# A change to a kernel

A Trainium2 kernel in raw Bass for eight cores. Each change is traced through the code before it is run; then its result is given, and at the end why.

## The inputs

From the reference program:

~~~python
D_MODEL = 2048
BATCH = 8
SEQ = 2048
DEPTH = 1
CHUNK = 64
SUB_CHUNK = 16
N_SUB = CHUNK // SUB_CHUNK
A_HEADS = 8
A_HEAD_DIM = 128
A_WIDTH = A_HEADS * A_HEAD_DIM
B_HEADS = 4
B_KEY_DIM = 128
B_VAL_DIM = 256
B_KEY_WIDTH = B_HEADS * B_KEY_DIM
B_VAL_WIDTH = B_HEADS * B_VAL_DIM
GK_RANK = 16
GATE_LOGIT_NORMALIZER = 16.0
IN_WIDTH = 4 * A_WIDTH + 2 * B_KEY_WIDTH + 2 * B_VAL_WIDTH + GK_RANK + 2 * D_MODEL
FFN_HIDDEN = -(-(8 * D_MODEL) // (3 * 256)) * 256
N_MOD = 6
EPS = 1e-6
kernel_name = "hgrn2_gla_parallel_hybrid_adaln"
def setup_inputs(seed: int = 0) -> dict:
    key = jax.random.key(seed)
    ks = jax.random.split(key, 20)
    D, L = D_MODEL, DEPTH
    def nrm(k, shape, s):
        return jax.random.normal(k, shape, jnp.float32) * s
    return {
        "x": nrm(ks[0], (BATCH, SEQ, D), 1.0),
        "c": nrm(ks[1], (BATCH, D), 1.0),
        "w_ada": nrm(ks[2], (L, D, N_MOD * D), 0.5 * D ** -0.5),
        "b_ada": nrm(ks[3], (L, N_MOD * D), 0.01),
        "norm1_w": 1.0 + nrm(ks[4], (L, D), 0.02),
        "w_in": nrm(ks[5], (L, D, IN_WIDTH), D ** -0.5),
        "w_gk2": nrm(ks[6], (L, GK_RANK, B_KEY_WIDTH), GK_RANK ** -0.5),
        "b_gk2": nrm(ks[7], (L, B_KEY_WIDTH), 0.01),
        "lb_param": nrm(ks[8], (L + 1, A_WIDTH), 0.5),
        "a_norm_w": 1.0 + nrm(ks[9], (L, A_HEAD_DIM), 0.02),
        "b_norm_w": 1.0 + nrm(ks[10], (L, B_VAL_DIM), 0.02),
        "w_up_a": nrm(ks[11], (L, A_WIDTH, D), A_WIDTH ** -0.5),
        "w_up_b": nrm(ks[12], (L, B_VAL_WIDTH, D), B_VAL_WIDTH ** -0.5),
        "w_o": nrm(ks[13], (L, D, D), D ** -0.5),
        "norm2_w": 1.0 + nrm(ks[14], (L, D), 0.02),
        "w_ffn_in": nrm(ks[15], (L, D, 2 * FFN_HIDDEN), D ** -0.5),
        "w_ffn_out": nrm(ks[16], (L, FFN_HIDDEN, D), FFN_HIDDEN ** -0.5),
        "final_norm_w": 1.0 + nrm(ks[17], (D,), 0.02),
    }
~~~

## The kernel

This version passes the check below. Parts that the changes do not touch are left out, as marked.

~~~python
import numpy as np
import concourse.bass as bass
import concourse.mybir as mybir
from concourse.bass_utils import run_bass_kernel_spmd
from contextlib import ExitStack
F32 = mybir.dt.float32
BF16 = mybir.dt.bfloat16
AF = mybir.ActivationFunctionType
ALU = mybir.AluOpType
D = 2048
T = 2048
ST = 1024
NST = T // ST
EPS = 1e-6
KB = 1024
NSLOT = 7
SM_BADA = 0
SM_N1 = 96
# ... lines 19 to 26 left out
NSM = 183
HEADS = [('B', 0), ('A', 0), ('A', 1), ('B', 1), ('A', 2), ('A', 3), ('B', 2), ('A', 4), ('A', 5), ('B', 3), ('A', 6), ('A', 7)]
NSTEP = {'A': 8, 'B': 12, 'C': 8}
TAIL = {
    'A': [['T1'], ['A0', 'KV0'], ['A1'], ['O00', 'KV1'], ['N0'], ['O10'], ['N1'], []],
# ... lines 32 to 37 stand in the diff
        self.h = h
        self.name = name
        self.n = 0
        self.marks = {}
    def up(self, key=None, by=1):
        self.n += by
        if key is not None:
            self.marks[key] = self.n
        return by
    def at(self, key):
        return self.marks.get(key, 1) if Count.counting else self.marks[key]
# ... lines 49 to 52 left out
        self.at = {}
class NoIns:
    def then_inc(self, sem, by=1):
        return self
class NoEngine:
    def wait_ge(self, sem, value):
        return None
    def matmul(self, *a, **k):
        return NoIns()
    def transpose(self, *a, **k):
        return NoIns()
    def activation(self, *a, **k):
        return NoIns()
    def tensor_tensor(self, *a, **k):
        return NoIns()
    def tensor_scalar(self, *a, **k):
        return NoIns()
    def scalar_tensor_tensor(self, *a, **k):
        return NoIns()
# ... lines 72 to 77 left out
    def dma_start(self, *a, **k):
        return NoIns()
def build_nc():
# ... lines 81 to 88 left out
    w_in_d = din("w_in_l", [88, 128, 2048])
# ... lines 90 to 96 left out
    es = ExitStack()
    with es:
# ... lines 99 to 102 left out
        PBb = es.enter_context(nc.psum_tensor("PB", [128, 4096], F32))
# ... lines 104 to 107 left out
        def r1(off, n, dt):
            return mem(R1b, off, n, dt)
# ... lines 110 to 113 left out
        def H(t, hf):
            return t[:, hf * 512:hf * 512 + 512]
        def col(t, c):
            return t[:, c:c + 1]
        o = 0
        cm = cs(o, 512, F32); o += 2048
        m2 = cs(o, 512, BF16); o += 1024
        ident = cs(o, 128, BF16); o += 256
        ones = cs(o, 128, BF16); o += 256
        smalls = cs(o, NSM, F32); o += 768
        mod = cs(o, 96, F32); o += 384
        a1 = cs(o, 16, F32); o += 64
# ... lines 126 to 133 left out
        wgk2 = cs(o, 512, F32); o += 2048
        wgkl = cs(o, 512, BF16); o += 1024
        persA = [cs(o + h * 512, 128, F32) for h in range(8)]; o += 4096
        persB = [cs(o + h * 1024, 256, F32) for h in range(4)]; o += 4096
        rowbuf = [cs(16 * KB, 512, F32), r23(84 * KB, 512, F32)]
        m128 = cs(18 * KB, 512, BF16)
        condw = cs(19 * KB, 512, BF16)
        one_f = cs(20 * KB, 1, F32)
        def sm(c0, n=1):
            return smalls[:, c0:c0 + n]
        hT = [r1(kc * 2048, 1024, BF16) for kc in range(16)]
        yT = [r1(32 * KB + c * 2048, 1024, BF16) for c in range(16)]
        xres = [r23(58 * KB + fc * 4096, 1024, F32) if fc < 8 else r1(32 * KB + (fc - 8) * 4096, 1024, F32) for fc in range(16)]
        mg = [r23(c * 2048, 1024, BF16) for c in range(16)]
        h2 = mg
        xall = [r23(fc * 4096, 1024, F32) for fc in range(16)]
        Wb = 32 * KB
        Fw = [r23(Wb + i * 4096, 1024, F32) for i in range(6)]
        F0, F1, F2, F3, F4, F5 = Fw
        gkl = r23(Wb + 4096, 1024, F32)
        sqA0 = [r23(72 * KB, 1024, BF16), r23(74 * KB, 1024, BF16)]
        rsA = r23(76 * KB, 1024, F32)
        sqD = [r23(38 * KB, 1024, BF16), r23(40 * KB, 1024, BF16)]
        rsD = r23(42 * KB, 1024, F32)
        tmE = [r23(46 * KB + i * 2048, 512, F32) for i in range(4)]
        actT = [r23(Wb + j * 2048, 1024, BF16) for j in range(11)]
# ... lines 160 to 165 stand in the diff
            return mem(base, off + lo[0] * 2048, 8 * 1024, BF16).rearrange("p (k t) -> p k t", t=1024)[:, :, lo[1] * 512:lo[1] * 512 + 512]
        class Seven:
            def __init__(self, base, off, tbase, toff, S, U2, U3):
                self.B11, self.B12, self.B21, self.B22 = (quarter(base, off, q) for q in ((0, 0), (0, 1), (8, 0), (8, 1)))
                self.W11, self.W12, self.W21, self.W22 = (wide(base, off, q) for q in ((0, 0), (0, 1), (8, 0), (8, 1)))
                self.T = {}
                self.WT = {}
                for n, name in enumerate(('T2', 'T3', 'T4')):
# ... lines 174 to 210 left out
        def bank(b):
            return PBb[:, b * 512:(b + 1) * 512]
# ... lines 213 to 215 left out
        B_T, B_A, B_S, B_O = 4, 5, 6, 7
        def sem(name):
            return Count(es.enter_context(nc.semaphore(name)), name)
        full_pd = [sem(f"product_full_{i}") for i in range(2)]
        free_pd = [sem(f"product_read_{i}") for i in range(2)]
        full = {b: sem(f"bank_full_{b}") for b in range(4, 8)}
        free = {b: sem(f"bank_read_{b}") for b in range(4, 8)}
# ... lines 223 to 225 left out
        act_sq = sem("squares_written")
        act_norm = sem("norm_root_done")
        act_h = sem("scalar_hidden_written")
        act_front = sem("gate_exponentials_written")
        act_tail = sem("head_root_written")
        dve_small = sem("vector_smalls_done")
        dve_mod = sem("modulation_columns_written")
        dve_x = sem("normed_input_written")
        dve_h = sem("vector_hidden_written")
# ... lines 235 to 242 left out
        dve_seven = sem("part_read_by_vector")
        dve_sum = sem("operand_sums_written")
        every = [product7, act_seven, dve_seven, dve_sum, *full_pd, *free_pd, *full.values(), *free.values(), pe_sq, pe_ada, act_small, act_sq, act_norm, act_h,
                 act_front, act_tail, dve_small, dve_mod, dve_x, dve_h, dve_front, dve_state, dve_y, dve_mg, dve_res, dve_out]
# ... lines 247 to 253 stand in the diff
        def pair_of(u):
            return (u % 4) // 2
        def level(u):
            return 2 * (u // 4) + u % 2 + 1
        def pd_use(key):
            u = pd.n
# ... lines 260 to 276 stand in the diff
        def wait_bank_free(e, b):
            if banks[b].n > 1:
                e.wait_ge(free[b].h, banks[b].n - 1)
        def wait_bank_read(e, b, key):
            e.wait_ge(free[b].h, banks[b].at[key])
        def pair_uses(p):
            return 2 * (pd.n // 4) + min(max(pd.n % 4 - 2 * p, 0), 2)
        seven_pair = Uses()
        def seven_bank(key, which):
            p = seven_pair.at.get(key, 0)
            return bank(2 * p + which if which < 2 else 2 * (1 - p) + which - 2)
        def slot_ap(key, n, dt=BF16):
# ... lines 289 to 293 left out
        def wait_pair_free(e, u):
            if pair_of(u) in left:
                for c, k in left.pop(pair_of(u)):
                    e.wait_ge(c.h, c.at(k))
            if u >= 4 and u % 2 == 0:
                e.wait_ge(free_pd[pair_of(u)].h, 2 * (u // 4))
        def pe_half(e, key, wkey, chunks, hf, each=None, width=128):
            u = pd_use(key)
            p = pair_of(u)
            wait_pair_free(e, u)
            wait_loaded(e, wkey)
            w = slot_ap(wkey, 2048)
            out = bank(u % 4)
            nk = len(chunks)
            for kc in range(nk):
                if each is not None:
                    each(kc)
                ins = e.matmul(out, w[:, kc * 128:(kc + 1) * 128], H(chunks[kc], hf), start=(kc == 0), stop=(kc == nk - 1))
            ins.then_inc(full_pd[p].h, full_pd[p].up(key))
        def pe_seven(e, key, prev, w1, w2, X, read_c, t1):
# ... lines 314 to 319 left out
            def part(name, out, lhs, rhs, first):
                for k in range(8):
                    ins = e.matmul(out, lhs[:, k * 128:(k + 1) * 128], rhs(k), start=first and k == 0, stop=k == 7,
                                   skip_group_check=not first)
# ... lines 324 to 354 left out
        def pe_up(e, name, s, fc, hf, chunks):
# ... lines 356 to 360 left out
            for kc in range(8):
                ins = e.matmul(bank(4 + hf), w[:, kc * 128:(kc + 1) * 128], H(chunks[kc], hf), start=(kc == 0), stop=(kc == 7))
            ins.then_inc(full[4 + hf].h, full[4 + hf].up(key))
        def pe_squares(e, src, acc, key, first, last, halves=(0, 1)):
            for hf in halves:
                ins = e.matmul(bank(acc + hf), ones, H(src, hf), start=first, stop=last)
            ins.then_inc(pe_sq.h, pe_sq.up(key))
        def pe_ada_part(e, blk, kq, c, sem_, key):
            wait_loaded(e, ('ada', blk, kq))
            w = slot_ap(('ada', blk, kq), 2048)
            for j in range(4):
                kc = kq * 4 + j
                ins = e.matmul(PBb[32 * j:32 * j + 32, c:c + 512], condw[:, kc * 32:kc * 32 + 32], w[:, j * 512:(j + 1) * 512],
                               start=kq == 0, stop=kq == 3)
            if kq < 3:
                ins.then_inc(pe_ada.h, pe_ada.up(('ada', blk, kq)))
            else:
                ins.then_inc(sem_.h, sem_.up(key))
        def pe_ada_turn(e, blk, out, sem_, key):
            rb = row_of(blk)
            for j in range(4):
# ... lines 382 to 388 stand in the diff
            for kq in range(4):
                pe_ada_part(e, blk, kq, (u % 4) * 512, full_pd[pair_of(u)], ('ada', blk))
        def pe_turn_pd(e, blk):
            wait_evicted(e, ('ada', blk))
            u = pd_use(('turn', blk))
            wait_pair_free(e, u)
# ... lines 395 to 408 stand in the diff
            name = ('q', 'f', 'v0', 'g0')[slot // 2] if kind == 'A' else ('v0', 'v1', 'k', 'q', 'g0', 'g1')[slot // 2]
            if kind == 'B' and slot == 2:
                for f in range(2):
                    u = pd_use(('gk2', s, i, f))
                    p = pair_of(u)
                    wait_pair_free(e, u)
                    if f == 0:
# ... lines 416 to 422 stand in the diff
            for b in range(8):
                ins = e.transpose(pt_bf[:, b * 128:(b + 1) * 128], src[:, b * 128:(b + 1) * 128], ident)
            ins.then_inc(full[B_T].h, full[B_T].up(key))
        def pe_step(e, s, i, step):
            kind, h = HEADS[i]
            S = set_of(i)
# ... lines 429 to 436 left out
            elif step[0] == 'A':
                hf = int(step[1])
                bank_use(B_A, (step, s, i))
                wait_bank_free(e, B_A)
# ... lines 441 to 445 left out
                for j in range(4):
                    b = 4 * hf + j
                    ins = e.matmul(bank(B_A)[:, j * 128:(j + 1) * 128], S.P[:, b * 128:(b + 1) * 128], S.Q[:, b * 128:(b + 1) * 128],
                                   start=True, stop=True)
                ins.then_inc(full[B_A].h, full[B_A].up((step, s, i)))
            elif step[:2] == 'KV':
# ... lines 452 to 454 left out
                wait_bank_free(e, B_S)
                wait_bank_free(e, B_O)
                if hf == 0:
                    wait_bank_read(e, B_T, ('K', s, i))
                    wait_bank_read(e, B_T, ('V%d' % (ne - 1), s, i))
                for ci in range(nch):
                    bk, sl, b, p0, kp = kv_place(C, nch * hf + ci, ci)
                    for ec in range(ne):
                        ins = e.matmul(bank(bk)[:, sl * dv + ec * 128:sl * dv + ec * 128 + 128], S.KT[p0:p0 + kp, b * 128:(b + 1) * 128],
                                       S.VT[ec][p0:p0 + kp, b * 128:(b + 1) * 128], start=True, stop=True)
                ins.then_inc(full[B_O].h, full[B_O].up((step, s, i)))
            elif step[0] == 'O':
                hf, ec = int(step[1]), int(step[2])
                bank_use(B_A, (step, s, i))
                wait_bank_free(e, B_A)
                wait_bank_read(e, B_A, ('A%d' % hf, s, i))
                M = mask_buf(i, hf)
                npc = 128 // C
                for j in range(4):
# ... lines 474 to 478 left out
                    for cc in range(npc):
                        ci = j * npc + cc
                        c0 = b * 128 + cc * C
                        ins = e.matmul(bank(B_A)[:, j * 128 + cc * C:j * 128 + cc * C + C],
                                       S_bf[:, ci * dv + ec * 128:ci * dv + ec * 128 + 128], S.Q[:, c0:c0 + C],
                                       start=False, stop=(cc == npc - 1))
                ins.then_inc(full[B_A].h, full[B_A].up((step, s, i)))
            elif step[0] == 'N':
                hf = int(step[1])
                nb = B_T if hf == 0 else B_S
                bank_use(nb, (step, s, i))
                wait_bank_free(e, nb)
                wait_bank_read(e, B_A, ('O%d%d' % (hf, ne - 1), s, i))
                for ec in range(ne):
                    ins = e.matmul(bank(nb), ones, S.SQ[ec], start=(ec == 0), stop=(ec == ne - 1))
                ins.then_inc(full[nb].h, full[nb].up((step, s, i)))
        def kv_place(C, c, ci):
            if C == 64:
# ... lines 497 to 506 stand in the diff
                pe_gk_low(e, s)
            else:
                e.wait_ge(dve_x.h, dve_x.at(('n', 15)))
            blk = 8
            for i, (kind, h) in enumerate(HEADS):
                for slot in range(NSTEP[kind]):
# ... lines 513 to 518 left out
                    if s == 0 and (i, slot) in ADA_AT:
                        pe_ada_pd(e, blk)
# ... lines 521 to 550 left out
        def pe_ada_merge(e, fc):
            blk, kq = ada_merge(fc)
# ... lines 553 to 593 left out
        def pe_ffn(e, s, before):
# ... lines 595 to 603 left out
            def add_input():
                while todo:
                    c = todo.pop()
                    e.wait_ge(act_sq.h, act_sq.at(('n', c)))
# ... lines 608 to 616 left out
            for q in range(4):
# ... lines 618 to 621 left out
                for fc in range(16):
                    for hf in range(2):
# ... lines 624 to 629 left out
                        pe_half(e, ('fo', s, q, fc, hf), ('fo', s, q, fc), actT, hf, each=hidden if fc == 0 else None)
                    add_input()
                    if q == 3:
                        if fc == 1:
                            e.wait_ge(act_norm.h, act_norm.at(('rsD', s, 1)))
                        if fc > 0:
                            e.wait_ge(act_sq.h, act_sq.at(('g', s, fc - 1)))
                            pe_squares(e, sqG[(fc - 1) % 2], B_T, ('g', s, fc - 1), fc == 1, False)
            if s + 1 < NST:
                e.wait_ge(act_h.h, act_h.at(('h', s + 1, 15)))
                pe_gk_low(e, s + 1)
            e.wait_ge(act_sq.h, act_sq.at(('g', s, 15)))
            pe_squares(e, sqG[1], B_T, ('g', s, 15), False, True)
# ... lines 643 to 656 stand in the diff
                before = pe_out(e, s)
                pe_ffn(e, s, before)
        def act_rsqrt(e, dst, src, n, key):
            e.activation(out=dst, in_=src, func=AF.Ln, bias=EPS, scale=1.0 / n).then_inc(act_norm.h, act_norm.up())
            e.wait_ge(act_norm.h, act_norm.n)
            e.activation(out=dst, in_=dst, func=AF.Exp, scale=-0.5).then_inc(act_norm.h, act_norm.up(key))
        def act_evict(e, key, out, func, **kw):
            wait_product(e, key)
            e.activation(out=out, in_=pd_ap(key), func=func, **kw).then_inc(read_of(key).h, read_of(key).up())
        def act_front_part(e, s, i, slot):
            kind, h = HEADS[i]
            S = set_of(i)
            hf = slot % 2
            if kind == 'A':
# ... lines 671 to 678 left out
                elif slot < 4:
                    if slot == 2 and i > 0:
                        e.wait_ge(dve_front.h, dve_front.at(('p', s, i - 1, 1) if HEADS[i - 1][0] == 'A' else ('scan', s, i - 1, 1)))
                    act_evict(e, ('f', s, i, hf), H(F0, hf), AF.Tanh, scale=0.5)
                elif slot == 4:
                    for f in range(2):
                        e.wait_ge(dve_front.h, dve_front.at(('f', s, i, f)))
                        e.activation(out=H(F2, f), in_=H(F0, f), func=AF.Ln).then_inc(act_front.h, act_front.up(('ln', s, i, f)))
                elif slot == 5:
                    act_decays(e, s, i, -1.0, 1.0)
                if slot in (4, 5):
                    if slot == 4 and i == 1 and s > 0:
                        for k in range(8):
                            e.wait_ge(osem[k], 16 * s)
                    act_evict(e, ('v0', s, i, hf), H(S.V[0], hf), AF.Copy)
                elif slot in (6, 7):
# ... lines 695 to 704 stand in the diff
                            e.wait_ge(dve_front.h, dve_front.at(('p', s, i - 1, 1)))
                        for f in range(2):
                            key = ('gk2', s, i, f)
                            wait_product(e, key)
                            e.activation(out=H(F0, f), in_=pd_ap(key), func=AF.Exp, bias=col(nbgk, h), scale=-1.0).then_inc(
                                read_of(key).h, read_of(key).up())
                        for f in range(2):
                            wait_evicted(e, ('gk2', s, i, f))
                            e.activation(out=H(F0, f), in_=H(F0, f), func=AF.Ln, bias=1.0).then_inc(act_front.h, act_front.up(('ln', s, i, f)))
                    else:
                        act_decays(e, s, i, 1.0 / 16.0, -1.0 / 16.0)
                    act_evict(e, ('v1', s, i, hf), H(S.V[1], hf), AF.Copy)
                elif slot >= 8:
                    act_wait_gates(e, s, i)
                    name = 'g0' if slot < 10 else 'g1'
                    act_evict(e, (name, s, i, hf), H(S.G[int(name[1])], hf), AF.Silu)
# ... lines 721 to 723 left out
        def act_decays(e, s, i, minus, plus):
# ... lines 725 to 727 left out
                wait_evicted(e, ('q', s, i - 1, 1))
            for f in range(2):
                e.wait_ge(dve_front.h, dve_front.at(('scan', s, i, f)))
                e.activation(out=H(F4, f), in_=H(F2, f), func=AF.Exp, scale=minus).then_inc(act_front.h, act_front.up(('em', s, i, f)))
# ... lines 732 to 742 stand in the diff
            if step in ('V0', 'V1', 'T1', 'K'):
                key = ('K', s, i) if step == 'T1' else (step, s, i)
                e.wait_ge(full[B_T].h, full[B_T].at(key))
                dst = S.VT[int(step[1])] if step[0] == 'V' else S.KT
                e.activation(out=dst, in_=pt_bf, func=AF.Copy).then_inc(free[B_T].h, free[B_T].up())
            elif step[0] == 'O':
# ... lines 749 to 756 left out
                e.wait_ge(full[B_A].h, full[B_A].at((step, s, i)))
                e.activation(out=o_sb[ec if ne > 1 else hf], in_=bank(B_A), func=AF.Copy).then_inc(act_tail.h, act_tail.up(('o', s, i, hf, ec)))
                e.activation(out=S.SQ[ec], in_=bank(B_A), func=AF.Square).then_inc(free[B_A].h, free[B_A].up())
            elif step[0] == 'N':
# ... lines 761 to 766 left out
                e.wait_ge(full[nb].h, full[nb].at((step, s, i)))
                e.activation(out=rstd_t, in_=bank(nb), func=AF.Ln, bias=EPS, scale=1.0 / dv).then_inc(free[nb].h, free[nb].up())
                wait_bank_read(e, nb, (step, s, i))
                e.activation(out=rstd_t, in_=rstd_t, func=AF.Exp, scale=-0.5).then_inc(act_tail.h, act_tail.up(('rstd', s, i, hf)))
# ... lines 771 to 783 left out
        def act_row_pd(e, blk):
            key = ('ada', blk)
            wait_product(e, key)
            c = (pd.at[key] % 4) * 512
            e.activation(out=row_of(blk), in_=PBb[:, c:c + 512], func=AF.Copy).then_inc(read_of(key).h, read_of(key).up())
# ... lines 789 to 852 left out
        def act_norm2(e, s, hf, n):
            for _ in range(n):
# ... lines 855 to 859 left out
                elif k <= 16:
                    e.wait_ge(dve_res.h, dve_res.at(('tm', s, hf, k - 1)))
                    e.activation(out=H(h2[k - 1], hf), in_=tmE[(k - 1) % 4], func=AF.Identity, bias=col(mod, 48 + k - 1),
                                 scale=col(a2, k - 1)).then_inc(act_h.h, act_h.up(('h2', s, hf, k - 1)))
        def act_ffn(e, s):
# ... lines 865 to 896 left out
            def ahead(parts):
                for k in parts:
                    if k < 16:
                        wait_loaded(e, ('x', s + 1, 0, k))
                        e.activation(out=slot_ap(('x', s + 1, 0, k), 1024), in_=slot_ap(('x', s + 1, 0, k), 1024, F32), func=AF.Square).then_inc(act_sq.h, act_sq.up(('n', k)))
# ... lines 902 to 904 left out
                    else:
                        c = k - 17
                        e.wait_ge(dve_x.h, dve_x.at(('n', c)))
                        e.activation(out=hT[c], in_=slot_ap(('x', s + 1, 1, c), 1024, F32), func=AF.Identity, bias=col(mod, c),
                                     scale=col(a1, c)).then_inc(act_h.h, act_h.up(('h', s + 1, c)))
                    return
            for q in range(4):
# ... lines 912 to 914 left out
                for fc in range(16):
                    if q == 3:
# ... lines 917 to 919 left out
                        e.activation(out=sqG[fc % 2], in_=xres[fc], func=AF.Square).then_inc(act_sq.h, act_sq.up(('g', s, fc)))
                        ahead(two)
            if s + 1 < NST:
                act_gk_low(e, s + 1)
            e.wait_ge(pe_sq.h, pe_sq.at(('g', s, 15)))
            act_rsqrt(e, rsG, pq, D, ('rsG', s))
        def scalar_program(e):
            e.wait_ge(csem['smalls'], 16)
            e.wait_ge(dve_small.h, dve_small.at('ones'))
            e.activation(out=condw.rearrange("p (k w) -> p k w", w=32)[:, :, 0:1], in_=sm(SM_CT, 16).rearrange("p (k o) -> p k o", o=1),
                         func=AF.Silu).then_inc(act_small.h, act_small.up('cond'))
            e.wait_ge(dve_small.h, dve_small.at('lbt'))
            e.activation(out=lb, in_=lbt, func=AF.Sigmoid).then_inc(act_small.h, act_small.up('lb'))
            e.wait_ge(act_small.h, act_small.n)
            e.activation(out=omlb, in_=lb, func=AF.Identity, bias=1.0, scale=-1.0).then_inc(act_small.h, act_small.up())
            e.wait_ge(act_small.h, act_small.n)
            e.activation(out=fsc, in_=omlb, func=AF.Identity, scale=0.5).then_inc(act_small.h, act_small.up('fsc'))
# ... lines 937 to 956 stand in the diff
                act_out(e, s)
                act_ffn(e, s)
        def dve_self(e, c):
            e.wait_ge(c.h, c.n)
        def dve_turn(e, blk, src, rd):
            e.tensor_tensor(out=mod[:, 4 * blk:4 * blk + 4], in0=src, in1=sm(SM_BADA + 4 * blk, 4), op=ALU.add).then_inc(rd.h, rd.up())
        def dve_turn_pd(e, blk):
            key = ('turn', blk)
            wait_product(e, key)
            c = (pd.at[key] % 4) * 512
            dve_turn(e, blk, PBb[:, c:c + 4], read_of(key))
        def dve_front_part(e, s, i, slot):
            kind, h = HEADS[i]
            S = set_of(i)
            hf = slot % 2
            if kind == 'A':
                if slot == 3:
                    for f in range(2):
                        wait_evicted(e, ('f', s, i, f))
                        e.tensor_scalar(out=H(F0, f), in0=H(F0, f), scalar1=col(fsc, h), scalar2=col(fof, h), op0=ALU.mult, op1=ALU.add).then_inc(
                            dve_front.h, dve_front.up(('f', s, i, f)))
                elif slot == 4:
                    for f in range(2):
                        e.wait_ge(act_front.h, act_front.at(('ln', s, i, f)))
                        dve_scan(e, H(F2, f), H(F2, f), f).then_inc(dve_front.h, dve_front.up(('scan', s, i, f)))
                elif slot == 6:
                    for f in range(2):
                        e.wait_ge(act_front.h, act_front.at(('em', s, i, f)))
                        e.scalar_tensor_tensor(out=H(S.P, f), in0=H(F0, f), scalar=1.0, in1=H(F4, f), op0=ALU.subtract, op1=ALU.mult).then_inc(
                            dve_front.h, dve_front.up(('p', s, i, f)))
                    dve_decayed(e, s, i, 64)
                    for f in range(2):
                        wait_evicted(e, ('q', s, i, f))
                        e.tensor_tensor(out=H(S.Q, f), in0=H(F5, f), in1=H(F3, f), op=ALU.mult).then_inc(
                            dve_front.h, dve_front.up(('q', s, i, f)))
            else:
                if slot == 3:
                    for f in range(2):
                        e.wait_ge(act_front.h, act_front.at(('ln', s, i, f)))
                        dve_scan(e, H(F2, f), H(F0, f), f).then_inc(dve_front.h, dve_front.up())
# ... lines 997 to 1018 left out
        def dve_decayed(e, s, i, C):
            S = set_of(i)
# ... lines 1021 to 1032 left out
        def dve_step(e, s, i, step):
            S = set_of(i)
# ... lines 1035 to 1039 left out
            elif step[:2] == 'KV':
# ... lines 1041 to 1051 left out
                for ci in range(nch):
# ... lines 1053 to 1055 left out
                    ins = e.scalar_tensor_tensor(out=state(ci + 1), in0=state(ci), scalar=col(S.ebl, c), in1=bank(bk)[:, sl * dv:(sl + 1) * dv],
# ... lines 1057 to 1068 left out
        def dve_norm(e, s, i, hf):
            kind, h = HEADS[i]
            S = set_of(i)
# ... lines 1072 to 1168 left out
            def up(name, fc):
                for hf in range(2):
                    dst = H(Fw[2 * (fc % 3) + (name == 'ub')], hf)
                    if fc < 2:
                        wait_evicted(e, ('mb' if name == 'ub' else 'ma', s, fc, 1))
                    else:
                        e.wait_ge(act_seven.h, act_seven.at((('m', s, fc), 'c12')))
                    key = (name, s, fc, hf)
                    e.wait_ge(full[4 + hf].h, full[4 + hf].at(key))
                    e.tensor_tensor(out=dst, in0=bank(4 + hf), in1=dst, op=ALU.mult).then_inc(free[4 + hf].h, free[4 + hf].up())
# ... lines 1179 to 1243 left out
        def dve_ffn(e, s):
# ... lines 1245 to 1304 left out
            def ahead():
                for c in pull:
                    if c == 0:
                        e.wait_ge(act_norm.h, act_norm.at(('rsN', s + 1)))
                    wait_loaded(e, ('x', s + 1, 1, c))
                    xc = slot_ap(('x', s + 1, 1, c), 1024, F32)
                    e.tensor_tensor(out=xc, in0=xc, in1=pr, op=ALU.mult).then_inc(dve_x.h, dve_x.up(('n', c)))
                    return
            for q in range(4):
                for j in range(3 if q == 0 else 0, 11):
                    pair7(q * 11 + j, j == 0 or q * 11 + j == 3, j == 10)
                for fc in range(16):
                    wait_product(e, ('fo', s, q, fc, 1))
                    key = ('fo', s, q, fc, 0)
                    e.scalar_tensor_tensor(out=xres[fc], in0=pd_ap(key, 1024), scalar=col(mod, 80 + fc), in1=xres[fc], op0=ALU.mult, op1=ALU.add).then_inc(
# ... lines 1320 to 1324 left out
            e.wait_ge(act_norm.h, act_norm.at(('rsG', s)))
            for fc in range(16):
                wait_evicted(e, ('fo', s, 3, fc, 1))
                e.scalar_tensor_tensor(out=xres[fc], in0=xres[fc], scalar=sm(SM_NF + fc), in1=rsG, op0=ALU.mult, op1=ALU.mult).then_inc(
                    dve_out.h, dve_out.up(('out', s, fc)))
        def vector_program(e):
            e.memset(ones, 1.0).then_inc(dve_small.h, dve_small.up())
            e.memset(condw, 0.0).then_inc(dve_small.h, dve_small.up())
            e.memset(one_f, 1.0).then_inc(dve_small.h, dve_small.up('ones'))
            for t in persA + persB:
                e.memset(t, 0.0).then_inc(dve_state.h, dve_state.up())
            e.wait_ge(csem['smalls'], 16)
# ... lines 1337 to 1357 stand in the diff
            e.wait_ge(act_small.h, act_small.at('nanw'))
            for s in range(NST):
                dve_heads(e, s)
                dve_merge(e, s)
# ... lines 1362 to 1370 left out
        def load(e, key, src, n, sem_, last, dt=BF16):
# ... lines 1372 to 1381 left out
        def load_up(e, key, src):
            load(e, key, src, 1024, full[5], (*key, 1))
        def load_tile(e, key, src, n=2048):
            last = (*key, 1)
            load(e, key, src, n, full_pd[pair_of(pd.at[last])], last)
        def load_ada(e, blk, sem_, key):
            for kq in range(4):
                load(e, ('ada', blk, kq), w_ada_d[blk * 4 + kq], 2048, pe_ada if kq < 3 else sem_, ('ada', blk, kq) if kq < 3 else key)
        def gpsimd_program(e):
            e.dma_start(out=m2, in_=cst_d[:, 128:640]).then_inc(csem['m2'], 16)
# ... lines 1392 to 1399 stand in the diff
                    if kind == 'A':
                        tiles = (('q', h), ('f', 8 + h), ('v0', 16 + h), ('g0', 24 + h))
# ... lines 1402 to 1407 stand in the diff
                            blk += 1
                def back(fc):
                    load_up(e, ('ub', s, fc), w_upb_d[fc])
                    load_up(e, ('ua', s, fc), w_upa_d[fc])
                for fc in range(2):
                    load_tile(e, ('ma', s, fc), w_in_d[56 + fc])
                    load_tile(e, ('mb', s, fc), w_in_d[72 + fc])
                back(0)
                back(1)
                for fc in range(2, 16):
                    load_seven(e, ('ma', s, fc), w_in_d[56 + fc], ('m', s, fc))
                    load_seven(e, ('mb', s, fc), w_in_d[72 + fc], ('m', s, fc))
                    if fc > 2:
                        back(fc - 1)
                    if s == 0 and fc >= 4:
                        blk, kq = ada_merge(fc)
# ... lines 1424 to 1450 left out
        def sync_program(e):
            e.dma_start(out=cm, in_=cst_d[:, 640:1152]).then_inc(csem['cm'], 16)
            e.dma_start(out=smalls, in_=smalls_d[:, :]).then_inc(csem['smalls'], 16)
            e.dma_start(out=wgk2, in_=wgk2_d[:, :]).then_inc(csem['wgk2'], 16)
            for fc in range(16):
                e.dma_start(out=xall[fc], in_=xT[fc, :, 0:ST]).then_inc(xsem[fc], 16)
            for s in range(NST):
# ... lines 1458 to 1461 left out
                for fc in range(8, 16):
                    if fc == 8:
                        e.wait_ge(full[5].h, full[5].at(('ua', s, 15, 1)))
# ... lines 1465 to 1470 left out
        def programs(pe, act, dve, pool, sp):
            for c in every:
                c.n = 0
            pd.n = ring.n = 0
# ... lines 1475 to 1480 stand in the diff
            scalar_program(act)
            vector_program(dve)
            gpsimd_program(pool)
            sync_program(sp)
# ... lines 1485 to 1495 left out
def make_consts():
    ident = np.eye(128, dtype=np.float32)
    j = np.arange(128)[:, None]
    i = np.arange(128)[None, :]
    m2 = ((j // 64 == i // 64) & (j <= i)).astype(np.float32)
# ... lines 1501 to 1505 left out
def prep_inputs(x, c, w_ada, b_ada, norm1_w, w_in, w_gk2, b_gk2, lb_param, a_norm_w, b_norm_w,
# ... lines 1507 to 1511 left out
    shared = {
        "wgk2": np.tile(np.concatenate([f(w_gk2)[0], np.zeros((16, 512), np.float32)]), (4, 1)),
# ... lines 1514 to 1553 left out
~~~

## The check

Each version is built for the chip and then run in the instruction-level simulator with its race detector on. The run must end, and the outputs must be finite and agree with the reference within bounds. A version can fail by a data race, a semaphore race, a deadlock, NaN or inf, wrong values, a read of memory that it has not written, or a refusal by the build. The simulator fills memory that was never written with NaN and refuses most reads of bytes that still belong to an earlier tile. The race detector takes semaphore waits and drains, with what follows from them, as order. Queue order serves between TensorE's matmuls and transposes, except in the row-tile case below; on another engine it does not order a compute instruction's write after an earlier compute instruction's read, whatever the distance. It also counts as data races, when nothing orders them, two engines on one PSUM bank and 32-partition quadrant, reads included; two matmuls from different row tiles of one tiling mode into one bank and quadrant; and two Pool instructions in which different Q7 cores both read or both write the same 16 partitions, the cores being counted from each operand's start partition. A wait on an engine's compute instruction covers its earlier compute instructions. Most reads of SBUF or PSUM bytes last written under another tensor's name are refused, padding included.

## Change 1, to the kernel above

~~~diff
--- before.py
+++ after.py
@@ -32,6 +32,8 @@
     'B': [['A0', 'KV0'], ['A1'], ['O00'], ['O01', 'KV1'], ['N0'], ['O10'], ['O11'], ['N1']],
 }
 ADA_AT = [(1, 0), (2, 0), (3, 0), (3, 8), (4, 0), (5, 0), (6, 0), (6, 8), (7, 0), (8, 0), (9, 0), (9, 8), (10, 0)]
+OPEN = [4, 0, 5, 1, 6, 2, 7, 3]
+EARLY = ['v0', 'v1', 'k']
 OWN = {'A': {6: ['V0']}, 'B': {8: ['V0'], 9: ['V1'], 10: ['K']}, 'C': {}}
 class Count:
     def __init__(self, h, name):
@@ -160,6 +162,7 @@
         sg = r23(54 * KB, 1024, F32)
         sqG = [r23(0, 1024, BF16), r23(2 * KB, 1024, BF16)]
         rsG = F5
+        early = {name: r1(32 * KB + n * 4096, 2048, BF16) for n, name in enumerate(EARLY)}
         def quarter(base, off, lo):
             return lambda k: mem(base, off + (lo[0] + k) * 2048, 1024, BF16)[:, lo[1] * 512:lo[1] * 512 + 512]
         def wide(base, off, lo):
@@ -247,7 +250,7 @@
         wsem = [es.enter_context(nc.semaphore(f"weights_landed_{i}")) for i in range(NSLOT)]
         xsem = [es.enter_context(nc.semaphore(f"input_landed_{i}")) for i in range(16)]
         osem = [es.enter_context(nc.semaphore(f"output_stored_{i}")) for i in range(16)]
-        csem = {k: es.enter_context(nc.semaphore(f"constant_landed_{k}")) for k in ('cm', 'm2', 'ident', 'smalls', 'wgk2', 'wgkl', 'm128')}
+        csem = {k: es.enter_context(nc.semaphore(f"constant_landed_{k}")) for k in ('cm', 'm2', 'ident', 'smalls', 'wgk2', 'wgkl', 'm128', *EARLY)}
         pd = Uses()
         banks = {b: Uses() for b in range(4, 8)}
         ring = Uses()
@@ -260,17 +263,27 @@
             pd.n += 1
             pd.at[key] = u
             return u
+        spare = {}
+        def spare_use(b, key):
+            spare[key] = b
+            bank_use(b, key)
         def pd_ap(key, n=512):
-            c = (pd.at[key] % 4) * 512
+            c = (spare[key] if key in spare else pd.at[key] % 4) * 512
             return PBb[:, c:c + n]
         def wait_product(e, key):
-            u = pd.at[key]
-            e.wait_ge(full_pd[pair_of(u)].h, level(u))
+            if key in spare:
+                e.wait_ge(full[spare[key]].h, banks[spare[key]].at[key])
+            else:
+                u = pd.at[key]
+                e.wait_ge(full_pd[pair_of(u)].h, level(u))
         def wait_evicted(e, key):
-            u = pd.at[key]
-            e.wait_ge(free_pd[pair_of(u)].h, level(u))
+            if key in spare:
+                wait_bank_read(e, spare[key], key)
+            else:
+                u = pd.at[key]
+                e.wait_ge(free_pd[pair_of(u)].h, level(u))
         def read_of(key):
-            return free_pd[pair_of(pd.at[key])]
+            return free[spare[key]] if key in spare else free_pd[pair_of(pd.at[key])]
         def bank_use(b, key):
             banks[b].n += 1
             banks[b].at[key] = banks[b].n
@@ -382,7 +395,7 @@
                 ins = e.matmul(out[:, j:j + 1], rb[:, j * 128:(j + 1) * 128], one_f, start=True, stop=True)
             ins.then_inc(sem_.h, sem_.up(key))
         def row_of(blk):
-            return rowbuf[blk % 2 if blk < 8 else 0]
+            return rowbuf[OPEN.index(blk) % 2 if blk < 8 else 0]
         def pe_ada_pd(e, blk):
             u = pd_use(('ada', blk))
             wait_pair_free(e, u)
@@ -395,14 +408,22 @@
             pe_ada_turn(e, blk, PBb[:, (u % 4) * 512:(u % 4) * 512 + 4], full_pd[pair_of(u)], ('turn', blk))
         def pe_gk_low(e, s):
             for hf in range(2):
-                u = pd_use(('gkl', s, hf))
-                p = pair_of(u)
-                wait_pair_free(e, u)
+                key = ('gkl', s, hf)
+                if s == 0:
+                    b = B_S + hf
+                    spare_use(b, key)
+                    wait_bank_free(e, b)
+                    done = full[b]
+                else:
+                    u = pd_use(key)
+                    b = u % 4
+                    wait_pair_free(e, u)
+                    done = full_pd[pair_of(u)]
                 for kc in range(16):
                     j = kc % 4
-                    ins = e.matmul(PBb[32 * j:32 * j + 32, (u % 4) * 512:(u % 4) * 512 + 512], wgkl[:, kc * 32:(kc + 1) * 32], H(hT[kc], hf),
+                    ins = e.matmul(PBb[32 * j:32 * j + 32, b * 512:b * 512 + 512], wgkl[:, kc * 32:(kc + 1) * 32], H(hT[kc], hf),
                                    start=kc < 4, stop=kc >= 12)
-                ins.then_inc(full_pd[p].h, full_pd[p].up(('gkl', s, hf)))
+                ins.then_inc(done.h, done.up(key))
         def pe_front(e, s, i, slot):
             kind, h = HEADS[i]
             hf = slot % 2
@@ -416,7 +437,8 @@
                         wait_evicted(e, ('gkl', s, 1))
                     e.matmul(bank(u % 4), wgk2[:, h * 128:(h + 1) * 128], gkl[:, f * 512:f * 512 + 512],
                              start=True, stop=True).then_inc(full_pd[p].h, full_pd[p].up(('gk2', s, i, f)))
-            pe_half(e, (name, s, i, hf), (name, s, i), hT, hf)
+            if s > 0 or i > 0 or name not in EARLY:
+                pe_half(e, (name, s, i, hf), (name, s, i), hT, hf)
         def pe_transposes(e, src, key):
             bank_use(B_T, key)
             wait_bank_free(e, B_T)
@@ -497,10 +519,9 @@
                 return (B_S, B_O)[c % 2], ci // 2, c // 2, 64 * (c % 2), 64
             return (B_S, B_O)[ci // 2], ci % 2, c, 0, 128
         def pe_heads(e, s):
-            e.wait_ge(act_norm.h, act_norm.at(('rsA',) if s == 0 else ('rsG', s - 1)))
+            if s > 0:
+                e.wait_ge(act_norm.h, act_norm.at(('rsG', s - 1)))
             if s == 0:
-                e.wait_ge(act_h.h, act_h.at(('h', s, 14)))
-                e.wait_ge(dve_h.h, dve_h.at(('h', s, 15)))
                 e.wait_ge(csem['wgkl'], 16)
                 e.wait_ge(csem['wgk2'], 16)
                 e.wait_ge(csem['ident'], 16)
@@ -643,14 +664,52 @@
         def tensor_program(e):
             e.wait_ge(dve_small.h, dve_small.at('ones'))
             e.wait_ge(act_small.h, act_small.at('cond'))
-            for blk in range(8):
-                pe_ada_pd(e, blk)
-                if blk > 0:
-                    pe_turn_pd(e, blk - 1)
-                for c in (2 * blk, 2 * blk + 1):
-                    e.wait_ge(act_sq.h, act_sq.at(('a', c)))
-                    pe_squares(e, sqA0[c % 2], B_T, ('a', c), c == 0, c == 15)
-            pe_turn_pd(e, 7)
+            def turn(n):
+                blk = OPEN[n]
+                bank_use(B_O, ('turn', blk))
+                wait_bank_free(e, B_O)
+                wait_bank_read(e, B_S, ('ada', blk))
+                pe_ada_turn(e, blk, bank(B_O), full[B_O], ('turn', blk))
+            def add_chunks(g):
+                for name in EARLY:
+                    for hf in range(2):
+                        key = (name, 0, 0, hf)
+                        if g == 0:
+                            e.wait_ge(csem[name], 16)
+                            if name == 'k':
+                                spare_use(B_T + hf, key)
+                                wait_bank_free(e, B_T + hf)
+                            else:
+                                wait_pair_free(e, pd_use(key))
+                        for c in range(4 * g, 4 * g + 4):
+                            if name == EARLY[0] and hf == 0:
+                                if c % 2 == 0:
+                                    e.wait_ge(act_h.h, act_h.at(('h', 0, c)))
+                                else:
+                                    e.wait_ge(dve_h.h, dve_h.at(('h', 0, c)))
+                            ins = e.matmul(pd_ap(key), early[name][:, c * 128:(c + 1) * 128], H(hT[c], hf), start=c == 0, stop=c == 15,
+                                           skip_group_check=g > 0)
+                        if g == 3:
+                            done = full[B_T + hf] if name == 'k' else full_pd[pair_of(pd.at[key])]
+                            ins.then_inc(done.h, done.up(key))
+            for n, blk in enumerate(OPEN):
+                bank_use(B_S, ('ada', blk))
+                wait_bank_free(e, B_S)
+                for kq in range(4):
+                    pe_ada_part(e, blk, kq, B_S * 512, full[B_S], ('ada', blk))
+                    if kq == 0 and n > 0:
+                        turn(n - 1)
+                    if kq == 1 and n >= 2 and n % 2 == 0:
+                        add_chunks(n // 2 - 1)
+                    if n < 2:
+                        for c in (8 * n + 2 * kq, 8 * n + 2 * kq + 1):
+                            e.wait_ge(act_sq.h, act_sq.at(('a', c)))
+                            pe_squares(e, sqA0[c % 2], B_T, ('a', c), c == 0, c == 15)
+                    if n == 1 and kq == 3:
+                        for b in (B_T, B_A):
+                            bank_use(b, ('root',))
+            turn(7)
+            add_chunks(3)
             for s in range(NST):
                 pe_heads(e, s)
                 pe_merge(e, s)
@@ -695,10 +754,10 @@
                     act_wait_gates(e, s, i)
                     act_evict(e, ('g0', s, i, hf), H(S.G[0], hf), AF.Silu)
             else:
-                if i == 0 and slot == 0 and s == 0:
-                    act_gk_low(e, 0)
                 if slot in (0, 1):
                     act_evict(e, ('v0', s, i, hf), H(S.V[0], hf), AF.Copy)
+                    if i == 0 and slot == 1 and s == 0:
+                        act_gk_low(e, 0)
                 elif slot in (2, 3):
                     if slot == 2:
                         if i > 0:
@@ -732,11 +791,14 @@
             for f in range(2):
                 e.activation(out=H(F3, f), in_=H(F2, f), func=AF.Exp, scale=plus).then_inc(act_front.h, act_front.up(('ep', s, i, f)))
         def act_gk_low(e, s):
+            if s == 0:
+                for hf in range(2):
+                    act_evict(e, ('gkl', s, hf), H(gkl, hf), AF.Copy)
+                return
             wait_product(e, ('gkl', s, 0))
             wait_product(e, ('gkl', s, 1))
             key = ('gkl', s, 0)
-            c = (pd.at[key] % 4) * 512
-            e.activation(out=gkl, in_=PBb[:, c:c + 1024], func=AF.Copy).then_inc(read_of(key).h, read_of(key).up(by=2))
+            e.activation(out=gkl, in_=pd_ap(key, 1024), func=AF.Copy).then_inc(read_of(key).h, read_of(key).up(by=2))
         def act_step(e, s, i, step):
             S = set_of(i)
             dv, ne, C, nch = geom(i)
@@ -937,20 +999,30 @@
             e.activation(out=nanw, in_=sm(SM_ANW), func=AF.Identity, scale=-1.0).then_inc(act_small.h, act_small.up('nanw'))
             e.activation(out=nbgk, in_=sm(SM_BGK, 4), func=AF.Identity, scale=-1.0).then_inc(act_small.h, act_small.up('nbgk'))
             e.wait_ge(act_small.h, act_small.n)
-            for blk in range(8):
-                act_row_pd(e, blk)
-                for c in (2 * blk, 2 * blk + 1):
+            def row(n):
+                blk = OPEN[n]
+                e.wait_ge(full[B_S].h, full[B_S].at(('ada', blk)))
+                e.activation(out=row_of(blk), in_=bank(B_S), func=AF.Copy).then_inc(free[B_S].h, free[B_S].up())
+            for n in range(2):
+                for c in range(8 * n, 8 * n + 8):
                     if c >= 2:
                         e.wait_ge(pe_sq.h, pe_sq.at(('a', c - 2)))
                     e.wait_ge(xsem[c], 16)
                     e.activation(out=sqA0[c % 2], in_=xall[c], func=AF.Square).then_inc(act_sq.h, act_sq.up(('a', c)))
+                row(n)
             e.wait_ge(pe_sq.h, pe_sq.at(('a', 15)))
             act_rsqrt(e, rsA, pq, D, ('rsA',))
-            e.wait_ge(dve_mod.h, dve_mod.at('a1'))
-            for c in range(0, 16, 2):
-                e.wait_ge(dve_x.h, dve_x.at(('a', c)))
-                e.activation(out=hT[c], in_=xall[c], func=AF.Identity, bias=col(mod, c), scale=col(a1, c)).then_inc(
-                    act_h.h, act_h.up(('h', 0, c)))
+            for b in (B_T, B_A):
+                free[b].up()
+            for g in range(4):
+                e.wait_ge(dve_mod.h, dve_mod.at(('a1', g)))
+                for c in range(4 * g, 4 * g + 4, 2):
+                    e.wait_ge(dve_x.h, dve_x.at(('a', c)))
+                    e.activation(out=hT[c], in_=xall[c], func=AF.Identity, bias=col(mod, c), scale=col(a1, c)).then_inc(
+                        act_h.h, act_h.up(('h', 0, c)))
+                if g < 3:
+                    row(2 * g + 2)
+                    row(2 * g + 3)
             for s in range(NST):
                 act_heads(e, s)
                 act_merge(e, s)
@@ -1337,21 +1409,31 @@
             e.tensor_tensor(out=lbt, in0=sm(SM_LB0, 8), in1=sm(SM_LB1, 8), op=ALU.subtract).then_inc(dve_small.h, dve_small.up('lbt'))
             e.wait_ge(act_small.h, act_small.at('fsc'))
             e.tensor_tensor(out=fof, in0=lb, in1=fsc, op=ALU.add).then_inc(dve_small.h, dve_small.up('fof'))
-            for blk in range(8):
-                dve_turn_pd(e, blk)
-            dve_self(e, dve_small)
-            wait_evicted(e, ('turn', 7))
-            wait_evicted(e, ('turn', 6))
-            e.scalar_tensor_tensor(out=a1, in0=mod[:, 16:32], scalar=1.0, in1=sm(SM_N1, 16), op0=ALU.add, op1=ALU.mult).then_inc(
-                dve_mod.h, dve_mod.up('a1'))
-            e.wait_ge(act_norm.h, act_norm.at(('rsA',)))
-            for c in range(16):
+            def turn(n):
+                blk = OPEN[n]
+                e.wait_ge(full[B_O].h, full[B_O].at(('turn', blk)))
+                dve_turn(e, blk, bank(B_O)[:, 0:4], free[B_O])
+            def scaled(c):
                 e.tensor_tensor(out=xall[c], in0=xall[c], in1=rsA, op=ALU.mult).then_inc(dve_x.h, dve_x.up(('a', c)))
-            dve_self(e, dve_mod)
-            for c in range(1, 16, 2):
-                e.wait_ge(dve_x.h, dve_x.at(('a', c)))
-                e.tensor_scalar(out=hT[c], in0=xall[c], scalar1=col(a1, c), scalar2=col(mod, c), op0=ALU.mult, op1=ALU.add).then_inc(
-                    dve_h.h, dve_h.up(('h', 0, c)))
+            turn(0)
+            for g in range(4):
+                if g == 0:
+                    e.wait_ge(act_norm.h, act_norm.at(('rsA',)))
+                    for c in range(4):
+                        scaled(c)
+                else:
+                    turn(2 * g)
+                turn(2 * g + 1)
+                wait_bank_read(e, B_O, ('turn', OPEN[2 * g + 1]))
+                e.scalar_tensor_tensor(out=a1[:, 4 * g:4 * g + 4], in0=mod[:, 16 + 4 * g:20 + 4 * g], scalar=1.0, in1=sm(SM_N1 + 4 * g, 4),
+                                       op0=ALU.add, op1=ALU.mult).then_inc(dve_mod.h, dve_mod.up(('a1', g)))
+                dve_self(e, dve_mod)
+                for c in (4 * g + 1, 4 * g + 3):
+                    e.wait_ge(dve_x.h, dve_x.at(('a', c)))
+                    e.tensor_scalar(out=hT[c], in0=xall[c], scalar1=col(a1, c), scalar2=col(mod, c), op0=ALU.mult, op1=ALU.add).then_inc(
+                        dve_h.h, dve_h.up(('h', 0, c)))
+                for c in range(4 * g + 4, min(4 * g + 8, 16)):
+                    scaled(c)
             e.wait_ge(csem['cm'], 16)
             e.wait_ge(csem['m2'], 16)
             e.wait_ge(csem['m128'], 16)
@@ -1392,8 +1474,11 @@
             e.dma_start(out=ident, in_=cst_d[:, 0:128]).then_inc(csem['ident'], 16)
             e.dma_start(out=wgkl, in_=w_gkl_d[:, :]).then_inc(csem['wgkl'], 16)
             e.dma_start(out=m128, in_=cst_d[:, 1664:2176]).then_inc(csem['m128'], 16)
-            for blk in range(8):
-                load_ada(e, blk, full_pd[pair_of(pd.at[('ada', blk)])], ('ada', blk))
+            for n, blk in enumerate(OPEN):
+                load_ada(e, blk, full[B_S], ('ada', blk))
+                if n == 1:
+                    for name, at in (('v0', 40), ('v1', 41), ('k', 36)):
+                        e.dma_start(out=early[name], in_=w_in_d[at]).then_inc(csem[name], 16)
             for s in range(NST):
                 blk = 8
                 for i, (kind, h) in enumerate(HEADS):
@@ -1402,6 +1487,8 @@
                     else:
                         tiles = (('v0', 40 + 2 * h), ('v1', 41 + 2 * h), ('k', 36 + h), ('q', 32 + h), ('g0', 48 + 2 * h), ('g1', 49 + 2 * h))
                     for n, (name, at) in enumerate(tiles):
+                        if s == 0 and i == 0 and name in EARLY:
+                            continue
                         load_tile(e, (name, s, i), w_in_d[at])
                         if s == 0 and (i, 2 * n) in ADA_AT:
                             load_ada(e, blk, full_pd[pair_of(pd.at[('ada', blk)])], ('ada', blk))
@@ -1475,6 +1562,7 @@
             for b in banks.values():
                 b.n = 0
             norm2_at.clear()
+            spare.clear()
             left.clear()
             through.clear()
             tensor_program(pe)
~~~

### Trace

1. The hunks, in the diff's order.
   - `OPEN`, `EARLY`: block order 4,0,5,1,6,2,7,3 and three early weight names.
   - `early`: R1 at 32, 36 and 40 KiB, 4096 bytes each.
   - `csem`: one semaphore per early name.
   - `spare`, `spare_use`, `pd_ap`, `wait_product`, `wait_evicted`, `read_of`: products held in banks 4 to 7 use `full[b]`/`free[b]`.
   - `row_of`: row buffer parity by position in `OPEN`.
   - `pe_gk_low`: at s=0 uses banks B_S=6 and B_O=7.
   - `pe_front`: skips the three early products of head 0.
   - `pe_heads`: drops the `rsA`, `act_h` and `dve_h` waits at s=0.
   - `tensor_program`: ada in bank 6, turns in bank 7, chunk-wise early products in banks 0 to 3 and 4, 5; a `('root',)` use of banks 4, 5.
   - `act_front_part`, `act_gk_low`: gkl evicted per half, after v0.
   - `scalar_program`: `row`, grouped hT, bare `free[b].up()`.
   - `vector_program`: grouped turns, a1 and hT.
   - `gpsimd_program`: ada loads in `OPEN` order, early DMAs, skip of the old loads.
   - `programs`: clears `spare`.

2. Early weights. `early['k']` ends at 44 KiB of R1, inside `yT[0..5]`, while `hT` ends at 32 KiB. Are the bytes written before they are read? PE waits `csem[name]` for 16 before chunk 0, and the Trainium skill's DMA page says the full 16 means all data landed. The later yT writers need this head's tail steps on PE, which stand after `add_chunks(3)`. Columns go up to 16*128 = 2048, the tile's width. Closed.

3. Ada in bank 6. n=0: `banks[6].n` = 1, no wait. n=1: n = 2, waits `free[6]` >= 1, which `row(0)` gives. n=7 waits for 7. `full[6]` rises once per block, on kq=3. Scalar issues `row` twice before the root and 2*3 times in the groups, eight in all. So `pe_gk_low(0)`, making use 9, waits `free[6]` >= 8, which is met. Its own product adds one to `full[6]`, reaching 9, the value `wait_product` asks for. The count agrees with the hardware here.

4. Turns in bank 7. `turn(0)` is use 1; `turn(7)` is use 8. Each raises `full[7]` once, and Vector's `dve_turn` raises `free[7]` once. Can row(n) overwrite a row buffer that turn(n-2) still reads? `row(n)` waits `full[6]` of block n, whose matmuls PE issues after turn(n-2); PE matmuls complete in order, as the Trainium skill's TensorE page states. Closed.

5. Group columns. `OPEN[0]`=4 gives mod[16:20] and `OPEN[1]`=0 gives mod[0:4]; a1 group 0 reads mod[16:20]. For g=3, blocks 7 and 3 give mod[28:32] and mod[12:16]. `wait_bank_read(e, B_O, ...)` and `dve_self(e, dve_mod)` cover Vector's own reads; Scalar waits `('a1', g)`. The indices hold.

6. Early v0 and v1. These take pd uses 0 to 3, pairs 0 and 1, banks 0 to 3, with u < 4, so nothing is waited for. `full_pd` for key v0 hf 0 is raised at g=3, at level 1, then 2 for hf 1. Matches `level(u)`. The four-group accumulation starts only at c=0, and each of the banks belongs to one group, so no other `start` clears it.

7. Early k, in banks 4 and 5. Which count does PE wait on? At n=1, kq=3, PE runs
   `for b in (B_T, B_A): bank_use(b, ('root',))`.
   `pe_squares` makes no bank use and `programs` zeroes the counts, so `banks[4].n` = 1 and `banks[5].n` = 1. At n=2, kq=1, `add_chunks(0)` runs; for k, hf 0:
   `spare_use(B_T + hf, key)` makes `banks[4].n` = 2, then `wait_bank_free` sees 2 > 1 and issues `e.wait_ge(free[4].h, 1)`.

8. Who raises `free[4].h` before that? Candidates in issue order:
   - `row` raises `free[6]`; `dve_turn` raises `free[7]`.
   - `act_rsqrt(e, rsA, pq, D, ('rsA',))` is the reader of the squares. Both of its activations carry `.then_inc(act_norm.h, ...)` and nothing else.
   - After it stands `for b in (B_T, B_A): free[b].up()`. Does that reach the chip? `up` runs `self.n += by`, perhaps records a mark, and returns `by`. No instruction and no `then_inc` takes the returned value. It changes a Python count only, and the waits on this bank are computed from `banks[b].n`, not from `free[b].n`.
   So the semaphore is 0 when PE asks for 1.

9. Can a later instruction supply it? The other printed writers of `free[4]` are the `act_step` copies of transposes, the `('N0', ...)` root's Ln, `up` in `dve_merge`, and the eviction of k through `read_of`. Each needs a PE product into bank 4 that PE issues after this wait, since the engine's wait stands ahead of them in its program. The k eviction itself would call `wait_product`, which asks for `banks[4].at[key]` = 2 on `full[4]`, and PE raises `full[4]` only once for k at g=3: the `('root',)` use never raised `full[4]` either. A second mismatch of the same kind, in the same bank and in bank 5.

10. Do the others stop too? With PE held at n=2, kq=1, block 5 has only its first two parts issued, `full[6]` stays at 2, and Scalar's `row(2)` waits for 3. Vector stops in `turn(2)`, waiting for `full[7]` = 3. Pool goes on only until its weight ring fills. No engine can release PE.

11. Earlier stops or faults before this point. `add_chunks(0)` first does v0 and v1 for chunks 0 to 3, waiting hT 0 to 3. Those need `turn(0)` and `turn(1)`, both already issued, and `rsA`, whose squares all finish by n=1. Scalar's squares wait `pe_sq` of c-2, which PE issues in order: c=8 to 15 interleave with block 0. No earlier cycle appears. The matmul reuse of banks 4 and 5 against the rsqrt read of `pq` would be ordered by the very wait that hangs.

12. Weighing. Rows, turns, groups, early weights and the gkl path hold as traced. The root use of banks 4 and 5 is counted in Python without a hardware increment, so PE's wait `free[4] >= 1` is never met, on every schedule, early in the run. The forecast is a deadlock.

Verdict before the run: it deadlocks (chance of passing: 4 in 100).

### Result

The version deadlocked.

~~~text
DeadlockException: Deadlock detected!
simulate(): machine quiescent with 5 timeline(s) still parked — deadlock:
  Core 0: PE waits for ACT, ACT waits for PE.
  Core 0: PE is stuck at I-181 (EventSemaphore, just before kernel.py:690): bank_read_4 (Sem108) is 0 and must be >= 1. ACT I-21459 (Activation, kernel.py:809) would add 1, but comes 56 instructions after I-21403, where ACT is stuck; 144 more instructions would add to it.
  Core 0: ACT is stuck at I-21403 (EventSemaphore, just before kernel.py:1005): bank_full_6 (Sem106) is 2 and must be >= 3. PE I-201 (Matmult, kernel.py:386) would add 1, but comes 20 instructions after I-181, where PE is stuck; 33 more instructions would add to it.
  Core 0: DVE is stuck at I-24361 (EventSemaphore, just before kernel.py:1034): bank_full_7 (Sem107) is 2 and must be >= 3. PE I-213 (Matmult, kernel.py:395) would add 1, but comes 32 instructions after I-181, where PE is stuck; 57 more instructions would add to it.
  Core 0: PL is stuck at I-30873 (EventSemaphore, just before kernel.py:1460): modulation_part_done (Sem113) is 8 and must be >= 9. PE I-196 (Matmult, kernel.py:386) would add 1, but comes 15 instructions after I-181, where PE is stuck; 63 more instructions would add to it.
  Core 0: SP is stuck at I-32260 (EventSemaphore, just before kernel.py:1548): part_product_done (Sem130) is 0 and must be >= 98. PE I-4127 (Matmult, kernel.py:335) would add 1, but comes 3946 instructions after I-181, where PE is stuck; 769 more instructions would add to it.
~~~

## Trying a fix

Steps 7 to 9 found this fault: bank_read_4 is 0 against 1 because the `('root',)` use and bare `free[b].up()` execute nothing; `full[4]` and `full[5]` mismatch too. Dropping both suffices: chunk 0's `act_h` wait already follows the root's read of banks 4 and 5.

~~~diff
--- before.py
+++ after.py
@@ -706,7 +706,4 @@
                             e.wait_ge(act_sq.h, act_sq.at(('a', c)))
                             pe_squares(e, sqA0[c % 2], B_T, ('a', c), c == 0, c == 15)
-                    if n == 1 and kq == 3:
-                        for b in (B_T, B_A):
-                            bank_use(b, ('root',))
             turn(7)
             add_chunks(3)
@@ -1013,6 +1010,4 @@
             e.wait_ge(pe_sq.h, pe_sq.at(('a', 15)))
             act_rsqrt(e, rsA, pq, D, ('rsA',))
-            for b in (B_T, B_A):
-                free[b].up()
             for g in range(4):
                 e.wait_ge(dve_mod.h, dve_mod.at(('a1', g)))
~~~

The k halves become use 1 of banks 4 and 5: no free wait, one full increment each and one read each, so the next use asks for 1. PE reaches them after waiting for hT[0], which Scalar writes after the root. Banks 6 and 7 count to 9 and the pair parity holds. The risk is a left-out reader of k, or a left-out user of the early weights' bytes. Chance of passing: 84 in 100.

The patched version stopped with an error in the simulator.

~~~text
RuntimeError: Attempt to read from psum tensor PB but that data is in the middle of an accumulation group. 
~~~

### A second try, on top of the first

The deadlock is gone, so the first cause held; a fault that it hid now shows. The message, which names no engine or line, says that PB is read inside an open accumulation group. In `add_chunks` each early product opens its group at `c == 0` with the check on. For `g > 0` the matmuls pass `skip_group_check=g > 0`, the one with `stop=c == 15` included. Likely a skipped matmul does not close the simulator's group, so Scalar's first v0 read finds bank 0 open. The printed `part` in `pe_seven` differs: its first part closes with `stop=k == 7` checked, and only later parts skip. The six products need their closing matmul checked. Dropping the argument supplies that, as `pe_squares` does for groups interleaved with other banks, and needs no false early stop.

~~~diff
--- before.py
+++ after.py
@@ -688,6 +688,5 @@
                                 else:
                                     e.wait_ge(dve_h.h, dve_h.at(('h', 0, c)))
-                            ins = e.matmul(pd_ap(key), early[name][:, c * 128:(c + 1) * 128], H(hT[c], hf), start=c == 0, stop=c == 15,
-                                           skip_group_check=g > 0)
+                            ins = e.matmul(pd_ap(key), early[name][:, c * 128:(c + 1) * 128], H(hT[c], hf), start=c == 0, stop=c == 15)
                         if g == 3:
                             done = full[B_T + hf] if name == 'k' else full_pd[pair_of(pd.at[key])]
~~~

Every early product now has one checked start and one checked stop, in a bank that nothing else touches between them. The squares already stay open in banks 4 and 5 while parts and turns run in banks 6 and 7, so interleaving by bank should be accepted. Arithmetic and counts do not change. What remains is the inference about the skipped stop, and left-out readers and buffers that the run has not reached. Chance of passing: 82 in 100.

The patched version passed the check.

The first patch alone ended the deadlock but did not suffice for the check, since its run stopped at the accumulation-group error. The last run passed with both patches; the second was not tested alone, and the patched version was not run on a chip. It does not show which read raised the second message. The first patch cures the hang and the second turns the check back on for these matmuls. The second leaves their operands, `start` and `stop` values, waits and counts as they were, so it mends what the simulator records and not the arithmetic. All early products stay. Only the free-bank wait for k goes, for which the hT waits already stand. The printed lines show no further place to mend.

## Why change 1 failed

The deciding rule comes from the code: in this kernel a semaphore rises only through an instruction's `then_inc`, and `up` returns a number that a bare call throws away.

Before the change the squares booked no use of banks 4 and 5, and `pe_heads` waited on `act_norm` for `('rsA',)` before any head product, so no free count was needed for the root. The change dropped that wait at s=0. The patched version is ordered by data instead: `scaled(0)` waits for the root, hT[0] is made from its result, and PE waits for hT[0] before its first early matmul.

The second rule is the simulator's: a product whose accumulation group was opened with the check on may be read only when that group is closed, and the runs bear out that the closing matmul has to be one whose group check is on.

A chip would hang on the first fault too: the wait cannot be met, and the Trainium skill's hang page lists unsatisfiable semaphore waits first among kernel-level causes (not run). On the second, its PSUM page says that `last_mm` has no observable effect, so it is a matter of the simulator's bookkeeping.

The trace in hindsight. Steps 7 to 9 decided it, and they hold. The result confirms step 10: `bank_full_6` and `bank_full_7` at 2 with 3 required, and `modulation_part_done` at 8, which is 3 + 3 + 2 parts. SP, stuck on `part_product_done`, went unnamed.

The second mismatch in step 9 was never reached. The patched version lacks it: without the root use, k is use 1 of banks 4 and 5.

Step 6 checked `start` in the early accumulation but not what `skip_group_check=g > 0` does to its `stop`, and there the second fault lay. Step 2's order for yT rests on lines left out; the patched version keeps those buffers unchanged and passed.

To carry over. When a change books a bank use in a builder-side counter, check that an emitted instruction carries the matching `then_inc` on that bank's semaphore; a bare count update satisfies no wait. Where a product is accumulated in pieces, check too that the matmul that closes its group is not exempt from the group check.
